# A change to a kernel

A Trainium2 kernel in Tile. Each change is traced through the code before it is run; then its result is given, and at the end why.

## The inputs

From the reference program:

~~~python
D_MODEL = 1024
BATCH = 1
SEQ = 256
DEPTH = 2
D_MIX = D_MODEL
HG_HEADS = 4
HG_DK = 64
HG_DV = 64
HG_QK = HG_HEADS * HG_DK
HG_W = HG_HEADS * HG_DV
GD_HEADS = 4
GD_DK = 128
GD_DV = 128
GD_QK = GD_HEADS * GD_DK
GD_W = GD_HEADS * GD_DV
RG_W = D_MIX - HG_W - GD_W
RG_BLOCKS = 4
RG_BD = RG_W // RG_BLOCKS
RG_C = 8.0
CONV_W = 4
D_FF = 2816
CHUNK = 64
EPS = 1e-6
SPLIT_SIZES = (HG_QK, HG_QK, HG_W, HG_W, GD_QK, GD_QK, GD_W, GD_W, GD_HEADS, GD_HEADS, RG_W, RG_W)
SPLIT_POINTS = tuple(int(p) for p in np.cumsum(SPLIT_SIZES)[:-1])
N_IN = int(sum(SPLIT_SIZES))
DEPTH_2 = 1
PLE_DIM = 256
RET_HEADS = 4
RET_QK_DIM = 256
RET_V_DIM = 512
RET_CHUNK = 128
RET_ROPE_BASE = 10000.0
DIL_GROUPS = ((128, 1), (512, 4), (2048, 16))
DIL_SLOTS = 8
DIL_HEAD_DIM = 64
DIL_BLOCK = 128
ROPE_THETA = 500000.0
ROPE_DIM = DIL_HEAD_DIM // 4
D_FF_2 = 4 * D_MODEL
RET_QK_W = RET_HEADS * RET_QK_DIM
RET_V_W = RET_HEADS * RET_V_DIM
DIL_HEADS = len(DIL_GROUPS) * DIL_SLOTS
def setup_inputs(seed=0):
    out = dict(first_inputs(seed))
    for name, value in second_inputs(seed + 1).items():
        if name != "x":
            out[name + "_2"] = value
    return out
def setup_inputs(seed=0):
    import zlib
    import numpy as np
    out = dict(_drawn_inputs(seed))
    spreads = {}
    factors = {'hg_norm_w': 4.696,
     'gd_norm_w': 3.373,
     'rg_br': 6.645,
     'rg_bi': 4.56,
     'norm_ffn2': 3.65,
     'b_gate_2': 8.0,
     'g_post_mix_2': 4.082,
     'g_pre_mlp_2': 12.963,
     'g_post_mlp_2': 19.656,
     'g_pre_ple_2': 33.549,
     'b_ple_gate_2': 64.0,
     'g_post_ple_2': 25.806}
    for name, (base, spread) in spreads.items():
        noise = np.random.default_rng([zlib.crc32(name.encode()), seed]).standard_normal(out[name].shape)
        drawn = base * np.exp(spread * noise) if base else spread * noise
        out[name] = jnp.asarray(drawn.astype(out[name].dtype))
    for name, factor in factors.items():
        out[name] = (out[name] * factor).astype(out[name].dtype)
    return out
~~~

## The kernel

This version passes the check below. Parts that the changes do not touch are left out, as marked.

~~~python
from contextlib import ExitStack
import numpy as np
import concourse.bass as bass
import concourse.tile as tile
from concourse import mybir
F32 = mybir.dt.float32
F32R = mybir.dt.float32r
I32 = mybir.dt.int32
AF = mybir.ActivationFunctionType
ALU = mybir.AluOpType
AX = mybir.AxisListType
P = 128
S = 256
# ... lines 14 to 17 left out
class Weights:
# ... lines 19 to 22 left out
    def host(self):
        assert self.off == self.size
        return np.concatenate(self.parts)
class Weight:
    def __init__(self, all_, array):
        self.all, self.array = all_, array
# ... lines 29 to 34 left out
class Ctx:
    def __init__(self, tc, stack):
        self.tc = tc
        self.nc = tc.nc
        pool = lambda name, bufs, **k: stack.enter_context(tc.tile_pool(name=name, bufs=bufs, **k))
# ... lines 40 to 44 left out
        self.small = pool("small", 2)
# ... lines 46 to 56 left out
        self.ident = self.const.tile([P, P], F32, name="ident")
        nc.gpsimd.affine_select(self.ident, self.ones, pattern=[[-1, P]], compare_op=ALU.is_equal,
                                fill=0.0, base=0, channel_multiplier=1)
    def nm(self, s):
        self.n += 1
        return f"{s}_{self.n}"
    def wchunk(self, w, k0, nkt, c0, n, room=None):
# ... lines 64 to 69 left out
        nc.scalar.copy(h, raw)
        nc.vector.tensor_tensor(l, raw, h.bitcast(F32), op=ALU.subtract)
# ... lines 72 to 74 left out
    def x_tile(self, name="x", tag=None):
        if tag is None:
            self.nx += 1
            tag = self.xtags[self.nx % len(self.xtags)]
        return self.ps_x.tile([P, 512], F32, tag=tag, name=self.nm(name))
    def w2(self, name="w"):
        return self.w2p.tile([P, 520], F32, tag="w2", name=self.nm(name))[:, :512]
# ... lines 82 to 98 left out
    def mm_tok(self, o, xs, kt0, m, t, wh, wl, a, z):
        nc = self.nc
        tok = slice(t * P, (t + 1) * P)
# ... lines 102 to 107 left out
    def gemm_rows(self, xs, w, nkt, tail, js):
# ... lines 109 to 122 left out
        for t in range(2):
            for ch in range(2):
                for i, g in enumerate(range(ng - tail, ng)):
                    self.mm_tok(outs[ch][t], xs, g * KC, KC, t, *ws[ch][i], g == 0, g == ng - 1)
        return outs
    def gemm_feat(self, xs, w, nkt, c0, n):
# ... lines 129 to 132 left out
        for g in range(0, nkt, KC):
            m = min(KC, nkt - g)
            wh, wl = self.wchunk(w, g * P, m, c0, n)
            for b in range(nb):
                o = outs[b // 2][:, (b % 2) * S:(b % 2 + 1) * S]
                cs = slice(b * P, (b + 1) * P)
# ... lines 139 to 146 left out
    def split(self, h, l, src, scale=None):
        nc = self.nc
        if scale is None:
            nc.scalar.copy(h, src)
            nc.vector.tensor_tensor(l, src, h.bitcast(F32), op=ALU.subtract)
        else:
            nc.scalar.activation(h, src, AF.Copy, scale=scale)
            nc.vector.scalar_tensor_tensor(l, src, scale, h.bitcast(F32), op0=ALU.mult, op1=ALU.subtract)
    def rsqrt(self, out, x, shape, mul=None):
        nc = self.nc
        tl = lambda n: self.small.tile(shape, F32, tag=f"{n}{shape}", name=self.nm(n))
        one = shape == [P, 1]
        y, w, a = tl("rsy"), tl("rsw"), tl("rsa")
        nc.vector.tensor_scalar(y.bitcast(I32), x.bitcast(I32), -0.5, float(0x5f375a86), op0=ALU.mult, op1=ALU.add)
# ... lines 161 to 177 left out
class Stream:
# ... lines 179 to 184 left out
    def norm_T(self, wT, extra=None, by_tok=False):
# ... lines 186 to 194 left out
        if by_tok:
            for t in range(2):
                tok = slice(t * P, (t + 1) * P)
                for half in range(2):
                    ps = c.x_tile("xtr").rearrange("p (a b) -> p a b", a=4)
                    for k in range(4):
                        kt = half * 4 + k
                        nc.tensor.transpose(ps[:, k], self.x[:, t, kt * P:(kt + 1) * P], c.ident)
                    for k in range(4):
                        kt = half * 4 + k
                        c.split(h[:, kt, tok], l[:, kt, tok], ps[:, k], scale=wT[:, kt:kt + 1])
                for half in range(2):
                    squares(half, t)
        else:
            for half in range(2):
                for kp in range(2):
                    ps = c.x_tile("xtr").rearrange("p (a b) -> p a b", a=2)
                    for k2 in range(2):
                        kt = half * 4 + kp * 2 + k2
                        for t in range(2):
                            nc.tensor.transpose(ps[:, k2, t * P:(t + 1) * P], self.x[:, t, kt * P:(kt + 1) * P], c.ident)
                    for k2 in range(2):
                        kt = half * 4 + kp * 2 + k2
                        c.split(h[:, kt], l[:, kt], ps[:, k2], scale=wT[:, kt:kt + 1])
# ... lines 219 to 226 left out
def hidden_T(c, hT, hc, t, f0, n):
    nc = c.nc
    ps = c.x_tile("htr").rearrange("p (a b) -> p a b", a=4)
    nb = n // P
    for b in range(nb):
        nc.tensor.transpose(ps[:, b], hc[:, b * P:(b + 1) * P], c.ident)
# ... lines 233 to 235 left out
    c.split(h[:, k0:k0 + nb, t * P:(t + 1) * P], l[:, k0:k0 + nb, t * P:(t + 1) * P], ps[:, :nb])
def hidden_split(c, hT, hc, f0, nb):
# ... lines 238 to 240 left out
    c.split(h[:, k0:k0 + nb], l[:, k0:k0 + nb], hc)
def ffn(c, st, wT, wg, wu, wd, F):
    nc = c.nc
    xs, r = st.norm_T(wT)
    rbc = r_broadcast(c, r)
    rq = c.small.tile([P, 2], F32, tag="rr", name=c.nm("rr"))
    nc.vector.tensor_scalar(rq, r, 0.25, None, op0=ALU.mult)
    KF = F // P
    hT = [c.hT_tile(j) for j in range((KF + 7) // 8)]
    rb = bc(rbc.unsqueeze(1), [P, 2, S])
    for c0 in range(0, F, 512):
        n = min(512, F - c0)
        g = c.gemm_feat(xs, wg, 8, c0, n)
        gs = []
        for i in range(n // 256):
            gn, th = v2(c.w2("gn"), 2), v2(c.w2("th"), 2)
            nc.vector.tensor_tensor(gn, v2(g[i], 2), rb, op=ALU.mult)
            nc.scalar.activation(th, gn, AF.Tanh, scale=0.5)
            nc.vector.scalar_tensor_tensor(th, th, 1.0, gn, op0=ALU.add, op1=ALU.mult)
            gs.append(th)
        u = c.gemm_feat(xs, wu, 8, c0, n)
        for i in range(n // 256):
            nc.vector.tensor_tensor(gs[i], gs[i], v2(u[i], 2), op=ALU.mult)
            hidden_split(c, hT, gs[i], c0 + 256 * i, 2)
    for c0 in (0, 512):
        o = c.gemm_tok(hT, wd, 0, KF, c0, 512)
        for t in range(2):
# ... lines 268 to 274 stand in the diff
    out = {}
    out["triu"] = (t <= s) * 1.0
# ... lines 277 to 297 stand in the diff
        o += a.shape[1]
    return np.ascontiguousarray(np.concatenate(list(out.values()), 1).astype(np.float32)), layout
CONST_TAB, CONST_LAYOUT = consts_np()
def bc(ap, shape):
    return ap.broadcast_to(list(shape))
def log1p_small(c, out, e, shape):
    nc = c.nc
    z = c.small.tile(shape, F32, tag=f"lz{shape}", name=c.nm("lz"))
    z2 = c.small.tile(shape, F32, tag=f"lz2{shape}", name=c.nm("lz2"))
    a = c.small.tile(shape, F32, tag=f"la{shape}", name=c.nm("la"))
    nc.vector.tensor_scalar(z, e, 2.0, None, op0=ALU.add)
    nc.vector.reciprocal(z, z)
    nc.vector.tensor_tensor(z, z, e, op=ALU.mult)
    nc.vector.tensor_tensor(z2, z, z, op=ALU.mult)
    nc.vector.tensor_scalar(a, z2, 2.0 / 15, 2.0 / 13, op0=ALU.mult, op1=ALU.add)
    for k in (11, 9, 7, 5, 3, 1):
        nc.vector.tensor_tensor(a, a, z2, op=ALU.mult)
        nc.vector.tensor_scalar(a, a, 2.0 / k, None, op0=ALU.add)
    nc.vector.tensor_tensor(out, a, z, op=ALU.mult)
def softplus(c, out, x, shape):
    nc = c.nc
    e = c.small.tile(shape, F32, tag=f"spe{shape}", name=c.nm("spe"))
    l = c.small.tile(shape, F32, tag=f"spl{shape}", name=c.nm("spl"))
    nc.vector.scalar_tensor_tensor(e, x, -1.0, x, op0=ALU.mult, op1=ALU.max)
    nc.scalar.activation(e, e, AF.Exp, scale=-1.0)
# ... lines 323 to 328 left out
class MixParams:
    def __init__(self, c, cols, rows, rg_blocks):
# ... lines 331 to 333 left out
        self.row = c.const.tile([P, 2, 2, 4], F32, name="hrows")
        for i, nme in enumerate(("gd_dt_bias", "gd_a_log")):
            nc.sync.dma_start(self.row[:, i], rows[nme].partition_broadcast(P))
        self.nea = c.const.tile([P, 2, 4], F32, name="nea")
        nc.scalar.activation(self.nea, self.row[:, 1], AF.Exp)
        nc.vector.tensor_scalar(self.nea, self.nea, -1.0, None, op0=ALU.mult)
        self.bd = c.const.tile([P, 2, 2, 2, P], F32, name="bd")
        nc.gpsimd.memset(self.bd, 0.0)
        for L in range(2):
            for gi, nme in enumerate(("rg_wr", "rg_wi")):
                w = rg_blocks[nme]
                for b in range(2):
                    nc.sync.dma_start(self.bd[b * 64:(b + 1) * 64, L, gi, :, b * 64:(b + 1) * 64],
                                      w[L, b::2].rearrange("j i o -> i j o"))
        lam = c.const.tile([P, 4], F32, name="nlam")
        self.sp = c.const.tile([P, 4], F32, name="spl")
        nc.vector.tensor_scalar(lam, self.col["rg_lambda"], -1.0, None, op0=ALU.mult)
        softplus(c, self.sp, lam, [P, 4])
        nc.vector.tensor_scalar(self.sp, self.sp, -4.0, None, op0=ALU.mult)
# ... lines 353 to 361 left out
        for i in range(2):
            nc.vector.tensor_tensor(e[:, 2 * i:2 * i + 2], h[:, 2 * i:2 * i + 2], m, op=ALU.subtract)
        nc.scalar.activation(e, e, AF.Exp)
        nc.vector.tensor_tensor(m, e[:, 0:2], e[:, 2:4], op=ALU.add)
        nc.vector.reciprocal(m, m)
        for i in range(2):
            nc.vector.tensor_tensor(e[:, 2 * i:2 * i + 2], e[:, 2 * i:2 * i + 2], m, op=ALU.mult)
        nc.vector.tensor_tensor(m, e[:, 0:2], e[:, 2:4], op=ALU.add)
        nc.vector.tensor_tensor(self.lb, m, e[:, 0:2], op=ALU.subtract)
        nc.vector.tensor_scalar(self.lbc, self.lb, -0.5, 0.5, op0=ALU.mult, op1=ALU.add)
def load_consts(c, tab):
    t = c.keep.tile([P, CTAB], F32, tag="ctab", name="ctab")[:, :CONST_TAB.shape[1]]
    c.nc.sync.dma_start(t, tab)
    c.K = {n: t[:, o:o + w] for n, (o, w) in CONST_LAYOUT.items()}
    c.K["ident"] = c.ident
    c.seg = c.const.tile([P, 4, P], F32, name="seg")
    c.nc.vector.memset(c.seg, 1.0)
    c.nc.vector.memset(c.seg[:, :, 0:1], 0.0)
def r_broadcast(c, r):
    nc = c.nc
    ps = c.x_tile("rbc")
    for t in range(2):
        dg = c.small.tile([P, P], F32, tag="dg", name=c.nm("dg"))
        nc.vector.tensor_scalar(dg, c.ident, r[:, t:t + 1], None, op0=ALU.mult)
        nc.tensor.matmul(ps[:, t * P:(t + 1) * P], c.ones, dg, start=True, stop=True)
    o = c.small.tile([P, S], F32, tag="rbcs", name=c.nm("rbcs"))
    nc.scalar.copy(o, ps[:, :S])
# ... lines 389 to 395 stand in the diff
        self.w = w_in
        self.xs, self.r = st.norm_T(prm.col["norm_mix"][:, 8 * L:8 * L + 8])
# ... lines 398 to 403 stand in the diff
        self.AT = [sc[0][:, 3], sc[1][:, 0], sc[1][:, 1]]
        self.TT = [sc[1][:, 2], sc[1][:, 3]]
        self.T = [sc[2][:, 0], sc[2][:, 1]]
        self.V = sc[2][:, 2:4]
        self.E = [sc[3][:, i] for i in range(3)]
        rp = [c.rowp.tile([P, D], F32, tag="rowp", name=c.nm("hS")) for _ in range(2)]
        self.S = rp[0].rearrange("p (i t) -> p i t", t=P)
        self.Sx = rp[1][:, :512].rearrange("p (i t) -> p i t", t=P)
        self.Tc = [v2(rp[1][:, i:i + P], 4) for i in range(512, 1024, P)]
        s3 = [c.scratch(w) for w in ("h3", "l3")]
        v3 = lambda t, i, a: t[:, i * 512:(i + 1) * 512].rearrange("p (a b) -> p a b", a=a)
        self.q, self.k, self.cum = (v3(s3[0], i, 2) for i in range(3))
        self.hv, self.hgz = v3(s3[0], 3, 2), v3(s3[1], 0, 2)
        self.sz = s3[1][:, 512:1536].rearrange("p (a b) -> p a b", a=2)
        qb = lambda a: a.rearrange("p (i h t) -> p i h t", i=4, h=2)
        self.qbd = [qb(s3[1][:, 1536:2048]), qb(sc[3][:, 3].rearrange("p a b -> p (a b)"))]
        self.Z, self.og, self.gs = [], [], []
        d = {}
        tok = lambda c0, n: c.gemm_tok(self.xs, self.w, 0, 8, c0, n)
        steps = dict(
            ba=self.proj_ba, gates=self.gates,
            k=lambda: d.update(k=self.conv_feat(1536, 4)),
            v=lambda: d.update(v=self.conv_feat(2048, 8)),
            q=lambda: d.update(q=self.conv_feat(1024, 0)),
            dk=lambda: self.delta_k(d["k"]), solve0=lambda: self.delta_solve(0), solve1=lambda: self.delta_solve(1),
            dv0=lambda: self.delta_v(d["v"], 0), dv1=lambda: self.delta_v(d["v"], 1),
            dq=lambda: self.delta_q(d["q"], d["k"]),
            core0=lambda: self.delta_core(0), core1=lambda: self.delta_core(1),
            both=lambda: setattr(c, "xtags", ("xa", "xb")),
            hg=lambda: self.hg_prep(self.gemm(0, 512)), hgs=self.hg_scores,
            rg=lambda: self.rg(self.gemm(3080, 512)),
            vg=lambda: self.hg_vg(tok(512, 512)), hgo=self.hg_out,
            z=lambda: self.z_gate(tok(2560, 260), 0, 260), dout=self.delta_out,
            out=lambda: self.project(w_out))
        for s in MIX_ORDER:
            steps[s]()
            if s == "solve0":
                c.xtags = ("xb",)
    def project(self, w_out):
        c, st = self.c, self.st
        out = [[c.mm_tile() for _ in range(2)] for _ in range(2)]
        for i, k0 in enumerate((6, 0, 2, 4)):
# ... lines 446 to 455 left out
        ps = c.gemm_tok(self.xs, self.w, 0, 8, 2820, 260)
# ... lines 457 to 460 left out
    def z_gate(self, ps, f0, n):
        c, nc = self.c, self.nc
        for t in range(2):
            th = c.w2("th")[:, :n]
            nc.scalar.activation(th, ps[t][:, :n], AF.Tanh, scale=self.rh[:, t:t + 1])
            nc.vector.scalar_tensor_tensor(self.sz[:, t, f0:f0 + n], th, 1.0, ps[t][:, :n],
                                           op0=ALU.add, op1=ALU.mult)
    def gates(self):
        c, nc, L = self.c, self.nc, self.L
        sh = [P, 2, 4]
        tl = lambda s, n: c.small.tile(s, F32, tag=n, name=c.nm(n))
        x = tl(sh, "gx")
        g = tl(sh, "gg")
        self.beta = tl(sh, "beta")
        for t in range(2):
            nc.vector.tensor_tensor(x[:, t], self.ab[:, t, 4:8], self.prm.row[:, 0, L], op=ALU.add)
        softplus(c, g, x, sh)
        for t in range(2):
            nc.vector.tensor_tensor(g[:, t], g[:, t], self.prm.nea[:, L], op=ALU.mult)
        nc.scalar.activation(self.beta, self.ab[:, :, 0:4], AF.Tanh, scale=0.5)
        nc.vector.tensor_scalar(self.beta, self.beta, 0.5, 0.5, op0=ALU.mult, op1=ALU.add)
        self.g = g
        ps = c.x_tile("cum")
        g8 = g.rearrange("p a b -> p (a b)")
        nc.tensor.matmul(ps[:, 0:8], c.K["triu"], g8, start=True, stop=True)
        nc.tensor.matmul(ps[:, 8:12], c.K["sufs"], g[:, 0], start=True, stop=True)
        self.ncum = tl([P, 12], "ncum")
# ... lines 488 to 498 stand in the diff
            nc.scalar.activation(self.E[t], self.E[t], AF.Exp)
            if t == 1:
                for h in range(4):
                    nc.scalar.activation(self.E[2][:, h], ps[:, h], AF.Exp, bias=self.ncum[:, 8 + h:9 + h])
    def conv_feat(self, c0, blk):
        c, nc = self.c, self.nc
        ps = self.gemm(c0, 512)
        o = c.big("cv")[:, :1024].rearrange("p (b t) -> p b t", b=4)
        w = self.prm.col["gd_conv"][:, self.L * 48:(self.L + 1) * 48]
        for i in range(2):
            xp = c.w2p.tile([P, 520], F32, tag="w2", name=c.nm("xp"))[:, :518].rearrange("p (b t) -> p b t", b=2)
            nc.gpsimd.memset(xp[:, :, 0:3], 0.0)
            nc.vector.tensor_tensor(xp[:, :, 3:259], v2(ps[i], 2), bc(self.rbc.unsqueeze(1), [P, 2, S]), op=ALU.mult)
            wc = lambda tap: w[:, (blk + b) * 4 + tap:(blk + b) * 4 + tap + 1]
            for b2 in range(2):
                b = 2 * i + b2
                nc.scalar.activation(o[:, b], xp[:, b2, 0:S], AF.Copy, scale=wc(0))
            for b2 in range(2):
                b = 2 * i + b2
                for tap in range(1, 4):
                    nc.vector.scalar_tensor_tensor(o[:, b], xp[:, b2, tap:tap + S], wc(tap), o[:, b], op0=ALU.mult, op1=ALU.add)
        for i in range(2):
            th = v2(c.w2("th"), 2)
            nc.scalar.activation(th, o[:, 2 * i:2 * i + 2], AF.Tanh, scale=0.5)
            nc.vector.scalar_tensor_tensor(o[:, 2 * i:2 * i + 2], th, 1.0, o[:, 2 * i:2 * i + 2], op0=ALU.add, op1=ALU.mult)
        return o
    def lengths(self, src):
        c, nc = self.c, self.nc
        ps = c.x_tile("ssl")
# ... lines 528 to 536 left out
    def scores(self, k, src, i):
        c, nc = self.c, self.nc
        sb, tb = self.BLOCKS[i]
        ps = v2(c.x_tile("dS"), 4)
# ... lines 541 to 543 left out
    def delta_k(self, k):
        c, nc = self.c, self.nc
        tl = lambda n: c.small.tile([P, 2, 4], F32, tag=n, name=c.nm(n))
        ps = self.lengths(k)
# ... lines 548 to 554 left out
        for i in range(3):
            for h in range(4):
                nc.scalar.activation(self.E[i][:, h], self.E[i][:, h], AF.Copy, scale=cs[:, self.BLOCKS[i][0], h:h + 1])
            nc.vector.tensor_tensor(self.LT[i], self.scores(k, k, i), self.E[i], op=ALU.mult)
    def delta_v(self, v, t):
        c, nc = self.c, self.nc
        ps = v2(c.x_tile("vT"), 4)
        for h in range(4):
            nc.tensor.transpose(ps[:, h], v[:, h, t * P:(t + 1) * P], c.ident)
        for h in range(4):
            nc.scalar.activation(self.V[:, t, h], ps[:, h], AF.Copy, scale=self.vs[:, t, h:h + 1])
    def delta_q(self, q, k):
        c, nc = self.c, self.nc
        self.qe = c.small.tile([P, 2, 4], F32, tag="qe", name=c.nm("qe"))
        nc.vector.tensor_scalar(self.qe, self.lengths(q), 128 * EPS, 512 * EPS * EPS, op0=ALU.mult, op1=ALU.add)
        for i in range(3):
            nc.vector.tensor_tensor(self.AT[i], self.scores(k, q, i), self.E[i], op=ALU.mult)
    def delta_solve(self, t):
        c, nc, K = self.c, self.nc, self.c.K
        h4 = lambda a: bc(a.unsqueeze(1), [P, 4, a.shape[1]])
        mi = lambda n: K[n].bitcast(I32)
        qd = lambda q: slice(32 * q, 32 * q + 32)
        f = lambda a: a.rearrange("p h t -> p (h t)")
        bank = c.x_tile("sv", "xa")
        ps4 = lambda half, w: bank[:, 256 * half:256 * half + 4 * w].rearrange("p (h w) -> p h w", h=4)
        TTc, Tc = self.Tc[2 * t:2 * t + 2]
        T, TT, LT = self.T[t], self.TT[t], self.LT[t]
# ... lines 582 to 596 stand in the diff
            pm = TT if b in (4, 16) else T
            nc.scalar.copy(pm, h4(c.ident))
            q4 = lambda a: a.rearrange("p h (q w) -> p h q w", q=4)
            nc.vector.copy_predicated(q4(pm), q4(h4(mi(f"m{b}"))), bc(ps.unsqueeze(2), [P, 4, 4, 32]))
            pq = ps4(1, 32)
            mm4(pq, pm, TTc)
            nc.vector.transpose(f(Tc), f(pq))
            nc.scalar.copy(TTc, pq)
        ps = ps4(0, 32)
        mm4(ps, LT32, Tc)
# ... lines 607 to 629 stand in the diff
    def delta_core(self, t):
        c, nc = self.c, self.nc
        if t == 1:
            ps = v2(c.x_tile("LZ"), 4)
            for h in range(4):
                nc.tensor.matmul(ps[:, h], self.LT[2][:, h], self.Z[0][:, h], start=True, stop=True)
            nc.vector.tensor_tensor(self.V[:, 1], self.V[:, 1], ps, op=ALU.subtract)
        ps = v2(c.x_tile("Zp"), 4)
        for h in range(4):
            nc.tensor.matmul(ps[:, h], self.TT[t][:, h], self.V[:, t, h], start=True, stop=True)
        z = self.T[t]
        nc.scalar.copy(z, ps)
        self.Z.append(z)
        po = v2(c.x_tile("og"), 4)
        for h in range(4):
            if t == 0:
                nc.tensor.matmul(po[:, h], self.AT[0][:, h], self.Z[0][:, h], start=True, stop=True)
            else:
                nc.tensor.matmul(po[:, h], self.AT[2][:, h], self.Z[0][:, h], start=True, stop=False)
                nc.tensor.matmul(po[:, h], self.AT[1][:, h], self.Z[1][:, h], start=False, stop=True)
        o = self.TT[t]
        nc.scalar.copy(o, po)
        self.og.append(o)
        self.gs.append(self.head_scale(o, t, 4, P, self.qe[:, t]))
    def delta_out(self):
# ... lines 655 to 663 stand in the diff
        tl = lambda n: c.small.tile([P, H], F32, tag=n, name=c.nm(n), bufs=4)
        sq = v2(c.w2("sqo")[:, :H * dv], H)
        nc.scalar.activation(sq, po, AF.Square)
        ms, rs = tl("hms"), tl("hrs")
        nc.vector.tensor_reduce(ms, sq, axis=AX.X, op=ALU.add)
        nc.vector.scalar_tensor_tensor(ms, ms, 1.0 / dv, e, op0=ALU.mult, op1=ALU.add)
        c.rsqrt(rs, ms, [P, H], self.rh[:, t:t + 1])
        return rs
    def y_T(self, yt, t, k0, nb, w):
        c, nc = self.c, self.nc
        ps = v2(c.x_tile("yT"), 4)
        flat = yt.rearrange("p a b -> p (a b)")
        for b in range(nb):
            nc.tensor.transpose(ps[:, b], flat[:, b * P:(b + 1) * P], c.ident)
        tok = slice(t * P, (t + 1) * P)
        c.split(self.y[0][:, k0:k0 + nb, tok], self.y[1][:, k0:k0 + nb, tok], ps[:, :nb], scale=w)
    def hg_prep(self, ps):
        c, nc, L = self.c, self.nc, self.L
        rb = bc(self.rbc.unsqueeze(1), [P, 2, S])
        x = v2(c.w2("hx"), 2)
        e = v2(c.w2("he"), 2)
        th = v2(c.w2("th"), 2)
        nc.vector.tensor_tensor(x, v2(ps[1], 2), rb, op=ALU.mult)
        nc.scalar.activation(th, x, AF.Tanh, scale=0.5)
        for j in range(2):
            if L == 0:
                nc.vector.tensor_scalar(self.k[:, j], th[:, j], -0.5, 0.5, op0=ALU.mult, op1=ALU.add)
            else:
                nc.vector.tensor_scalar(self.k[:, j], th[:, j], -1.0, 1.0, op0=ALU.mult, op1=ALU.add)
                nc.vector.tensor_scalar(self.k[:, j], self.k[:, j], self.prm.lbc[:, j:j + 1], None, op0=ALU.mult)
        nc.vector.tensor_scalar(x, x, -43.0, None, op0=ALU.max)
        nc.scalar.activation(e, x, AF.Exp, scale=-1.0)
        lf = v2(c.w2("lf"), 2)
        if L == 0:
            nc.scalar.activation(lf, e, AF.Ln, bias=1.0)
            nc.vector.tensor_scalar(lf, lf, -1.0, None, op0=ALU.mult)
        else:
            l0 = v2(c.w2("l0"), 2)
            for j in range(2):
                nc.scalar.activation(l0[:, j], e[:, j], AF.Ln, bias=1.0, scale=self.prm.lb[:, j:j + 1])
            nc.scalar.activation(lf, e, AF.Ln, bias=1.0)
            nc.vector.tensor_tensor(lf, l0, lf, op=ALU.subtract)
        f = lambda a: a.rearrange("p a b -> p (a b)")
        nc.vector.tensor_tensor_scan(f(self.cum), f(c.seg), f(lf), 0.0, op0=ALU.mult, op1=ALU.add)
        qx = v2(c.w2("qx"), 2)
        th = v2(c.w2("th"), 2)
        nc.vector.tensor_tensor(qx, v2(ps[0], 2), rb, op=ALU.mult)
        nc.scalar.activation(th, qx, AF.Tanh, scale=0.5)
        nc.vector.scalar_tensor_tensor(self.q, th, 1.0, qx, op0=ALU.add, op1=ALU.mult)
# ... lines 713 to 739 stand in the diff
        nc.scalar.activation(A, A, AF.Exp)
        nc.vector.tensor_tensor(B[:, :, P:], A[:, :, P:], q[:, :, P:], op=ALU.mult)
        nc.vector.tensor_tensor(B[:, :, :P], A[:, :, :P], k[:, :, :P], op=ALU.mult)
        for par in range(2):
            pp = slice(par * 64, par * 64 + 64)
            ps = v2(c.x_tile("hS"), 4)
            for j in range(2):
                nc.tensor.matmul(ps[:, j], B[pp, j, :P], B[pp, j, P:], start=True, stop=True)
# ... lines 748 to 776 stand in the diff
        sq = v2(c.w2("sqh"), 8)
        pos = []
        for t in range(2):
            po = c.x_tile("oh")[:, :256]
            for h in range(4):
                j, par = h // 2, h % 2
                o = po[:, h * 64:(h + 1) * 64]
                vs = slice(h * 64, (h + 1) * 64)
                if t == 1:
                    nc.tensor.matmul(o, self.Sx[:, 2 * par + j], self.hv[:, 0, vs], start=True, stop=False)
                nc.tensor.matmul(o, self.S[:, (2 * j + t) * 2 + par], self.hv[:, t, vs], start=t == 0, stop=True)
            nc.scalar.activation(sq[:, 4 * t:4 * t + 4], v2(po, 4), AF.Square)
            pos.append(po)
        ms, rs = tl("hgm"), tl("hgr")
        nc.vector.tensor_reduce(ms.rearrange("p t h -> p (t h)"), sq, axis=AX.X, op=ALU.add)
        nc.vector.tensor_scalar(ms, ms, 1.0 / 64, EPS, op0=ALU.mult, op1=ALU.add)
        c.rsqrt(rs, ms, [P, 2, 4])
        nc.vector.tensor_tensor(rs, rs, bc(self.rh.unsqueeze(2), [P, 2, 4]), op=ALU.mult)
        g = self.hgz.rearrange("p t (h d) -> p (t h) d", h=4)
        nc.vector.tensor_tensor(g, g, bc(rs.rearrange("p t h -> p (t h)").unsqueeze(2), [P, 8, 64]), op=ALU.mult)
        for t in range(2):
            yt = c.w2("yth")[:, :256]
            nc.vector.tensor_tensor(yt, pos[t], self.hgz[:, t], op=ALU.mult)
            self.y_T(v2(yt, 4), t, 0, 2, self.prm.col["hg_norm_w"][:, self.L:self.L + 1])
    def rg(self, ps):
        c, nc, L, prm = self.c, self.nc, self.L, self.prm
        rb = bc(self.rbc.unsqueeze(1), [P, 2, S])
        wk = lambda n: v2(c.w2(n), 2)
        xp = c.w2p.tile([P, 520], F32, tag="w2", name=c.nm("rxp"))[:, :518].rearrange("p (b t) -> p b t", b=2)
# ... lines 806 to 818 left out
        for gi in range(2):
            pg = v2(c.x_tile("rgg"), 2)
            o = wk(f"rth{gi}")
            for b in range(2):
                nc.tensor.matmul(pg[:, b], prm.bd[:, L, gi, b], xc[:, b], start=True, stop=True)
                nc.scalar.activation(o[:, b], pg[:, b], AF.Tanh, scale=0.5,
# ... lines 825 to 827 left out
        for b in range(2):
            nc.vector.tensor_scalar(la[:, b], la[:, b], 1.0, prm.sp[:, 2 * L + b:2 * L + b + 1], op0=ALU.add, op1=ALU.mult)
        a, tl = wk("ra"), wk("rtl")
        nc.scalar.activation(a, la, AF.Exp)
# ... lines 832 to 835 left out
        nc.scalar.activation(m, m, AF.Sqrt, scale=-1.0)
# ... lines 837 to 845 left out
        nc.scalar.activation(g2, g2, AF.Tanh, scale=0.7978845608028654)
        nc.vector.scalar_tensor_tensor(g2, g2, 1.0, gx, op0=ALU.add, op1=ALU.mult)
        nc.vector.scalar_tensor_tensor(g2, g2, 0.5, hs, op0=ALU.mult, op1=ALU.mult)
        c.split(self.y[0][:, 6:8], self.y[1][:, 6:8], g2)
RH, RDK, RDV = 4, 256, 512
def tab2_np():
    f32 = np.float32
    s = np.arange(P)[:, None]
    t = np.arange(S)[None, :]
    lg = np.log1p(-(2.0 ** (-5.0 - np.arange(RH))))
    parts = {}
    for h in range(RH):
        d = t - s
        parts[f"dec{h}"] = np.where(d >= 0, np.exp(np.maximum(d, 0) * lg[h]), 0.0) * RDK ** -0.5
    q = np.arange(P)[:, None]
    for g, (w, dl) in enumerate(((128, 1), (512, 4), (2048, 16))):
        d = (q + P) - t
        ok = (d >= 0) & (d % dl == 0) & (d <= w)
        parts[f"msk{g}"] = np.where(ok, 0.0, -1e30)
    half = RDK // 2
    inv = 1.0 / 10000.0 ** np.linspace(0.0, 1.0, half)
    parts["invf"] = inv[:, None]
    fr = 500000.0 ** (-np.arange(0, 16, 2) / 16)
    parts["dfr"] = np.broadcast_to(fr[None, :], (P, 8))
# ... lines 870 to 873 left out
    return np.ascontiguousarray(np.concatenate(list(parts.values()), 1).astype(f32)), layout
# ... lines 875 to 892 left out
class Rope:
    def __init__(self, c, pos_row, pos_col, invf, dfr):
        nc = c.nc
        pi = c.w2("posi").bitcast(I32)[:, :S]
# ... lines 897 to 903 left out
        ci = c.small.tile([P, 2], I32, name="posc")
# ... lines 905 to 917 left out
class Block2:
# ... lines 919 to 928 left out
    def enter(self):
# ... lines 930 to 934 left out
        def second(half, t):
            j = c.w2("xw")
            cs = slice(half * 512, (half + 1) * 512)
# ... lines 938 to 973 left out
    def dil_proj(self):
        c, nc = self.c, self.nc
        sc = [c.scratch(w) for w in ("h2", "l2", "h3", "l3")]
        vw = lambda t, i: t[:, i * 1024:(i + 1) * 1024].rearrange("p (a b) -> p a b", a=4)
        self.qT = [vw(sc[0], 0), vw(sc[0], 1), vw(sc[1], 0)]
        self.kT = [vw(sc[1], 1), vw(sc[2], 0), vw(sc[2], 1)]
        self.dya = sc[3]
        self.dv = []
        for g in range(3):
            for c0, dst, rs in ((6144, self.qT, self.r8), (7680, self.kT, self.r)):
                ps = c.gemm_tok(self.xs, self.a["w_in_2"], 0, 8, c0 + g * 512, 512)
                for t in range(2):
                    x = c.w2("aq")
                    nc.scalar.activation(x, ps[t], AF.Copy, scale=rs[:, t:t + 1])
# ... lines 988 to 991 left out
                    cb = bc(self.rope.dcos[:, 8 * t:8 * t + 8].unsqueeze(1), [P, 8, 8])
                    sb = bc(self.rope.dsin[:, 8 * t:8 * t + 8].unsqueeze(1), [P, 8, 8])
# ... lines 994 to 997 left out
                    nc.vector.tensor_tensor(x1, ro(0), ro(1), op=ALU.subtract)
                    nc.vector.tensor_tensor(x2, ro(2), ro(3), op=ALU.add)
                    pt = v2(c.x_tile("qkT"), 4)
                    for j in range(4):
                        nc.tensor.transpose(pt[:, j], x[:, j * P:(j + 1) * P], c.ident)
                    nc.scalar.copy(dst[g][:, :, t * P:(t + 1) * P], pt)
            ps = c.gemm_tok(self.xs, self.a["w_in_2"], 0, 8, 9216 + g * 512, 512)
            v = c.big("dv")[:, :1024].rearrange("p (t f) -> p t f", t=2)
            for t in range(2):
                nc.scalar.activation(v[:, t], ps[t], AF.Copy, scale=self.r[:, t:t + 1])
            self.dv.append(v)
    def dil_attend(self):
# ... lines 1010 to 1013 left out
        at = [r[:, i * 384:(i + 1) * 384] for r in room for i in range(2)]
        for slot in range(8):
            sp, par = slot // 2, slot % 2
            pp = slice(par * 64, par * 64 + 64)
            mx = sm([P, 3, 2], "dmx")
            sc = []
            for g in range(3):
                ps = c.x_tile("dsc", "xb")
                q, k = self.qT[g][pp, sp], self.kT[g][pp, sp]
# ... lines 1023 to 1025 left out
                for t, cs in ((0, slice(0, P)), (1, slice(P, P + S))):
                    nc.vector.tensor_tensor_reduce(s[:, cs], ps[:, cs], self.tab[f"msk{g}"][:, (1 - t) * P:], 1.0, -3e38,
                                                   op0=ALU.add, op1=ALU.max, accum_out=mx[:, g, t:t + 1])
                sc.append(s)
# ... lines 1030 to 1035 left out
            for g in range(3):
                s = sc[g]
                for t, cs in ((0, slice(0, P)), (1, slice(P, P + S))):
                    nc.scalar.activation(s[:, cs], s[:, cs], AF.Exp, bias=nm[:, t:t + 1], accum_out=sums[:, g, t:t + 1])
                pt = c.x_tile("dpT", "xb")
                for j in range(3):
                    nc.tensor.transpose(pt[:, j * P:(j + 1) * P], s[:, j * P:(j + 1) * P], c.ident)
                w = at[3 + g]
                nc.scalar.copy(w, pt[:, :384])
# ... lines 1045 to 1049 left out
            vs = slice(slot * 64, slot * 64 + 64)
            po = v2(c.x_tile("pv", "xb")[:, :P], 2)
# ... lines 1052 to 1059 left out
    def dil_T(self):
        c, nc = self.c, self.nc
        self.yb = c.hT_tile(2)
        for t in range(2):
            pt = v2(c.x_tile("ybT"), 4)
            for j in range(4):
                nc.tensor.transpose(pt[:, j], self.ya[t][:, j * P:(j + 1) * P], c.ident)
            tok = slice(t * P, (t + 1) * P)
            c.split(self.yb[0][:, 0:4, tok], self.yb[1][:, 0:4, tok], pt)
    def rot_feat(self, c0):
        c, nc = self.c, self.nc
        ps = c.gemm_feat(self.xs, self.a["w_in_2"], 8, c0, 512)
        out = []
        for i in range(2):
# ... lines 1074 to 1076 left out
            nc.vector.tensor_tensor(a, p, bc(self.cosr.unsqueeze(1), [P, 2, S]), op=ALU.mult)
            nc.vector.tensor_tensor(b, p, bc(self.sinr.unsqueeze(1), [P, 2, S]), op=ALU.mult)
            nc.vector.tensor_tensor(o[:, 0], a[:, 0], b[:, 1], op=ALU.subtract)
# ... lines 1080 to 1082 left out
    def retain(self, h, q, k):
        c, nc = self.c, self.nc
        w = self.a["w_in_2"]
        ps = c.x_tile("rS")
# ... lines 1087 to 1095 left out
        for t in range(2):
            nc.scalar.activation(v[t], pv[t], AF.Copy, scale=self.r[:, t:t + 1])
        pg = c.gemm_tok(self.xs, w, 0, 8, 4096 + h * 512, 512)
        gt = []
        for t in range(2):
            g = c.w2("rg")
            nc.scalar.activation(g, pg[t], AF.Tanh, scale=self.rh[:, t:t + 1])
            nc.vector.scalar_tensor_tensor(g, g, 1.0, pg[t], op0=ALU.add, op1=ALU.mult)
            gt.append(g)
        for t in range(2):
            po = c.x_tile("ry")
# ... lines 1107 to 1119 left out
    def combine(self):
# ... lines 1121 to 1123 left out
        for ch in range(2):
            cs = slice(ch * 512, (ch + 1) * 512)
            th = []
            for i, c0 in enumerate((10752, 11776)):
                pg = c.gemm_tok(self.xs, self.a["w_in_2"], 0, 8, c0 + ch * 512, 512)
                for t in range(2):
                    g = c.w2("cg")
                    nc.vector.scalar_tensor_tensor(g, pg[t], self.r[:, t:t + 1], bg[i][:, cs], op0=ALU.mult, op1=ALU.add)
                    nc.scalar.activation(g, g, AF.Tanh, scale=0.5)
# ... lines 1133 to 1146 left out
        ps = c.gemm_rows(mT, self.a["w_o_2"], 8, 3, (0, 1, 2))
# ... lines 1148 to 1187 left out
        ps = c.gemm_rows(hT, self.a["w_down_2"], 32, 3, (0, 1, 2))
        self.ple_in()
        self.post(ps, gp, r2)
    def ple_in(self):
        c, nc = self.c, self.nc
        pt = c.x_tile("pT")
# ... lines 1194 to 1196 left out
        for k in range(2):
            for t in range(2):
                nc.tensor.transpose(pt[:, k * S + t * P:k * S + (t + 1) * P],
                                    pin[:, t * S + k * P:t * S + (k + 1) * P], c.ident)
        c.split(pT[:, 0:2], pT[:, 2:4], v2(pt, 2))
        self.es = [c.big("pe") for _ in range(2)]
        for ch in range(2):
            pe = c.gemm_tok((pT[:, 0:2], pT[:, 2:4]), self.a["w_ple_in_2"], 0, 2, ch * 512, 512,
                            outs=[c.x_tile("pe") for _ in range(2)])
            for t in range(2):
                nc.scalar.copy(self.es[t][:, ch * 512:(ch + 1) * 512], pe[t])
    def ple(self):
# ... lines 1209 to 1214 left out
        for t in range(2):
            vs = []
            for ch in range(2):
                cs = slice(ch * 512, (ch + 1) * 512)
                g = c.w2("pg")
                nc.vector.scalar_tensor_tensor(g, pg[ch][t], r[:, t:t + 1], bp[:, cs], op0=ALU.mult, op1=ALU.add)
                nc.scalar.activation(g, g, AF.Tanh, scale=0.5)
# ... lines 1222 to 1230 left out
            for ch in range(2):
                cs = slice(ch * 512, (ch + 1) * 512)
                nc.vector.scalar_tensor_tensor(vs[ch], vs[ch], rp, st.x[:, t, cs], op0=ALU.mult, op1=ALU.add)
                nc.sync.dma_start(self.a["out"][t * P:(t + 1) * P, cs], vs[ch])
def _cols(a, lead):
    a = np.asarray(a)
    a = a.reshape(a.shape[:-1] + (-1, 128))
    return np.moveaxis(a, -1, 0)
def pack_cols(inp):
# ... lines 1240 to 1242 left out
    parts["hg_norm_w"] = _cols(np.concatenate([inp["hg_norm_w"]] * 2, axis=-1), 1)
    parts["gd_conv"] = np.moveaxis(_cols(inp["gd_conv_w"], 2), 2, 3)
    parts["rg_conv"] = np.moveaxis(_cols(inp["rg_conv_w"], 2), 2, 3)
# ... lines 1246 to 1254 left out
    return np.ascontiguousarray(np.concatenate(arrs, axis=1)), layout
def block_kernel(tc, a, layout):
    with ExitStack() as stack:
        c = Ctx(tc, stack)
# ... lines 1259 to 1279 left out
def kernel(**inputs):
    import concourse.bacc as bacc
    from concourse.bass_utils import run_bass_kernel_spmd
    inp = {n: np.asarray(v) for n, v in inputs.items()}
    col, layout = pack_cols(inp)
    pos = inp["positions_2"].reshape(1, S)
    host = {"x": inp["x"][0], "col": col, "tab": CONST_TAB, "tab2": TAB2, "pos_row": pos,
            "pos_col": pos.reshape(2, P).T, "p_2": inp["p_2"][0, 0], "b_gate_2": inp["b_gate_2"][0]}
# ... lines 1288 to 1293 left out
    for n, v in host.items():
        v = np.ascontiguousarray(v)
# ... lines 1296 to 1308 left out
    return np.asarray(r.results[0]["out_0"]).reshape(1, S, D)
~~~

## The check

Each version is built for the chip and then run in the instruction-level simulator with its race detector on. The run must end, and the outputs must be finite and agree with the reference within bounds. A version can fail by a data race, a semaphore race, a deadlock, NaN or inf, wrong values, a read of memory that it has not written, or a refusal by the build. The simulator fills memory that was never written with NaN and refuses most reads of bytes that still belong to an earlier tile. Tile gives a tile its slot at its first write; tiles of one tag take their slots in the order in which the code first writes them, while other ready work may be reordered; a deadlock over slots is found when the kernel is built. The race detector takes semaphore waits and drains, with what follows from them, as order. Queue order serves between TensorE's matmuls and transposes, except in the row-tile case below; on another engine it does not order a compute instruction's write after an earlier compute instruction's read, whatever the distance. It also counts as data races, when nothing orders them, two engines on one PSUM bank and 32-partition quadrant, reads included; two matmuls from different row tiles of one tiling mode into one bank and quadrant; and two Pool instructions in which different Q7 cores both read or both write the same 16 partitions, the cores being counted from each operand's start partition. A wait on an engine's compute instruction covers its earlier compute instructions. Most reads of SBUF or PSUM bytes last written under another tensor's name are refused, padding included.

## Change 1, to the kernel above

~~~diff
--- before.py
+++ after.py
@@ -268,7 +268,7 @@
             xx = st.x[:, t, c0:c0 + 512]
             nc.vector.scalar_tensor_tensor(xx, o[t], rq[:, t:t + 1], xx, op0=ALU.mult, op1=ALU.add)
 CTAB = 1804
-LEVELS = (64, 32, 16, 8, 4, 2, 1)
+LEVELS = (64, 32, 16, 8, 4)
 def consts_np():
     i = np.arange(P)
     t, s = i[:, None], i[None, :]
@@ -277,21 +277,19 @@
     out["sufs"] = (t > s) * 1.0
     out["negm"] = np.where(t > s, -1e30, 0.0)
     own = lambda a: np.stack([a[r, 32 * (r // 32):32 * (r // 32) + 32] for r in range(P)])
-    for b in LEVELS:
+    for b in (16, 8, 4, 2, 1):
         m = (t // (2 * b) == s // (2 * b)) & ((t // b) % 2 == 1) & ((s // b) % 2 == 0)
         odd = np.nonzero((i // b) % 2)[0]
-        out[f"mc{b}"] = m[odd].T * 1.0
-        if b in (32, 64):
-            out[f"mt{b}"] = m.T * -1.0
-        elif b > 1:
+        if b in LEVELS:
+            out[f"mc{b}"] = m[odd].T * 1.0
+        if b > 1:
             out[f"m{b}"] = m * 1.0
         else:
             out["mto1"] = own(m.T * 1.0)
-    out["bd"] = (t // 32 == s // 32) * -1.0
+    out["g4"] = ((t // 4 == s // 4) & (t >= s)).T * 1.0
     out["io"] = own(np.eye(P))
     out["q4"] = (i[:, None] // 32 == np.arange(4)) * 1.0
     out["q2"] = (i[:, None] // 32 % 2 == np.arange(2)) * 1.0
-    out["hind"] = np.stack([(i < 64) * 1.0, (i >= 64) * 1.0], 1)
     layout, o = {}, 0
     for n, a in out.items():
         layout[n] = (o, a.shape[1])
@@ -389,7 +387,7 @@
     return o
 def v2(ap, a):
     return ap.rearrange("p (a b) -> p a b", a=a)
-MIX_ORDER = "rg ba k gates dk solve0 hg vg hgs v solve1 hgo both dv1 q dv0 dq core0 core1 z dout out".split()
+MIX_ORDER = "rg ba k gates dk solve0 hg vg hgs v solve1 hgo both dv1 q dv0 dq z core0 core1 dout out".split()
 class Mixer:
     def __init__(self, c, st, prm, w_in, w_out, L):
         self.c, self.nc, self.st, self.prm, self.L = c, c.nc, st, prm, L
@@ -398,6 +396,8 @@
         self.rbc = r_broadcast(c, self.r)
         self.rh = c.small.tile([P, 2], F32, tag="rh", name=c.nm("rh"))
         c.nc.vector.tensor_scalar(self.rh, self.r, 0.5, None, op0=ALU.mult)
+        self.r16 = c.small.tile([P, 2], F32, tag="r16", name=c.nm("r16"))
+        c.nc.vector.tensor_scalar(self.r16, self.r, 1.0 / 16, None, op0=ALU.mult)
         self.y = c.hT_tile(0)
         sc = [c.scratch(w).rearrange("p (n h t) -> p n h t", h=4, t=P) for w in ("h1", "l1", "h2", "l2")]
         self.LT = [sc[0][:, i] for i in range(3)]
@@ -488,11 +488,9 @@
         nc.vector.tensor_scalar(self.ncum[:, 0:8], ps[:, 0:8], -1.0, None, op0=ALU.mult)
         nc.vector.tensor_copy(self.ncum[:, 8:12], ps[:, 8:12])
         for t in range(2):
-            gb = v2(c.w2("gb")[:, :4 * P], 4)
-            nc.vector.tensor_copy(gb, bc(g[:, t].unsqueeze(2), [P, 4, P]))
             ps = v2(c.x_tile("cumrow"), 4)
             for h in range(4):
-                nc.tensor.matmul(ps[:, h], gb[:, h], c.K["triu"], start=True, stop=True)
+                nc.tensor.matmul(ps[:, h], bc(g[:, t, h:h + 1], [P, P]), c.K["triu"], start=True, stop=True)
             for h in range(4):
                 nc.vector.scalar_tensor_tensor(self.E[t][:, h], ps[:, h], self.ncum[:, 4 * t + h:4 * t + h + 1],
                                                c.K["negm"], op0=ALU.add, op1=ALU.min)
@@ -582,15 +580,20 @@
         def mm4(o, lhsT, rhs):
             for h in range(4):
                 nc.tensor.matmul(o[:, h], lhsT[:, h], rhs[:, h], start=True, stop=True)
+        def neg(o, i):
+            nc.scalar.activation(o, i, AF.Copy, scale=-1.0)
         LTb, LT32 = (c.ret.tile([P, 4, P], F32, tag="rot", name=c.nm("LTm")) for _ in range(2))
         T64, TT64 = (v2(T[:, i:i + 2].rearrange("p a b -> p (a b)"), 4) for i in (0, 2))
-        nc.vector.tensor_tensor(LTb, LT, h4(K["bd"]), op=ALU.mult)
+        nc.gpsimd.memset(LTb, 0.0)
+        nc.gpsimd.memset(LT32, 0.0)
+        for q in range(4):
+            neg(LTb[qd(q), :, qd(q)], LT[qd(q), :, qd(q)])
         nc.gpsimd.tensor_copy(TTc, h4(K["io"]))
         for q in range(4):
             nc.vector.copy_predicated(TTc[qd(q)], h4(mi("mto1"))[qd(q)], LTb[qd(q), :, qd(q)])
         nc.vector.transpose(f(Tc), f(TTc))
-        nc.vector.tensor_tensor(LT32, LT, h4(K["mt32"]), op=ALU.mult)
-        nc.vector.tensor_tensor(LT, LT, h4(K["mt64"]), op=ALU.mult)
+        for q in (0, 2):
+            neg(LT32[qd(q), :, qd(q + 1)], LT[qd(q), :, qd(q + 1)])
         for b in (2, 4, 8, 16):
             ps = ps4(0, 32)
             mm4(ps, LTb, Tc)
@@ -607,23 +610,23 @@
         PF = LTb
         nc.gpsimd.memset(PF, 0.0)
         for q in (1, 3):
-            nc.vector.tensor_copy(PF[qd(q), :, qd(q - 1)], ps[qd(q)])
+            nc.scalar.copy(PF[qd(q), :, qd(q - 1)], ps[qd(q)])
         pq = ps4(1, 32)
         mm4(pq, PF, TTc)
         for q in range(4):
             nc.scalar.activation(TT[:, :, qd(q)], TTc, AF.Copy, scale=K["q4"][:, q:q + 1])
         for q in range(2):
-            nc.vector.tensor_scalar(T64[:, :, qd(q)], Tc, K["q2"][:, q:q + 1], None, op0=ALU.mult)
-            nc.vector.tensor_scalar(TT64[:, :, qd(q)], TTc, K["q2"][:, q:q + 1], None, op0=ALU.mult)
+            nc.scalar.activation(T64[:, :, qd(q)], Tc, AF.Copy, scale=K["q2"][:, q:q + 1])
+            nc.scalar.activation(TT64[:, :, qd(q)], TTc, AF.Copy, scale=K["q2"][:, q:q + 1])
         for q in (0, 2):
             nc.vector.transpose(T64[qd(q + 1), :, 0:32], pq[qd(q)])
             nc.scalar.copy(TT[qd(q), :, qd(q + 1)], pq[qd(q)])
-        nc.vector.tensor_copy(TT64[qd(2), :, 32:64], pq[qd(2)])
+        nc.scalar.copy(TT64[qd(2), :, 32:64], pq[qd(2)])
         ps = ps4(0, 64)
-        mm4(ps, LT, T64)
+        mm4(ps, LT[0:64], T64[0:64])
         PF = LT32
         nc.gpsimd.memset(PF, 0.0)
-        nc.vector.tensor_copy(PF[64:, :, 0:64], ps[64:])
+        neg(PF[64:, :, 0:64], ps[64:])
         pq = ps4(1, 64)
         mm4(pq, PF, TT64)
         nc.scalar.copy(TT[0:64, :, 64:], pq[0:64])
@@ -655,9 +658,8 @@
         c, nc = self.c, self.nc
         for t in range(2):
             yt, sz = v2(c.w2("yt"), 4), v2(self.sz[:, t], 4)
-            for h in range(4):
-                nc.vector.scalar_tensor_tensor(yt[:, h], self.og[t][:, h], self.gs[t][:, h:h + 1], sz[:, h],
-                                               op0=ALU.mult, op1=ALU.mult)
+            nc.vector.tensor_tensor(yt, self.og[t], sz, op=ALU.mult)
+            nc.vector.tensor_tensor(yt, yt, bc(self.gs[t].unsqueeze(2), [P, 4, P]), op=ALU.mult)
             self.y_T(yt, t, 2, 4, self.prm.col["gd_norm_w"][:, self.L:self.L + 1])
     def head_scale(self, po, t, H, dv, e):
         c, nc = self.c, self.nc
@@ -713,27 +715,18 @@
     def hg_vg(self, ps):
         c, nc = self.c, self.nc
         for t in range(2):
-            nc.vector.tensor_scalar(self.hv[:, t], ps[t][:, :256], self.r[:, t:t + 1], 1.0 / 16, op0=ALU.mult, op1=ALU.mult)
+            nc.scalar.activation(self.hv[:, t], ps[t][:, :256], AF.Copy, scale=self.r16[:, t:t + 1])
             th = c.w2("th")[:, :256]
             nc.scalar.activation(th, ps[t][:, 256:], AF.Tanh, scale=self.rh[:, t:t + 1])
             nc.vector.scalar_tensor_tensor(self.hgz[:, t], th, 1.0, ps[t][:, 256:], op0=ALU.add, op1=ALU.mult)
     def hg_scores(self):
         c, nc = self.c, self.nc
         q, k, cum = self.q, self.k, self.cum
-        fl = lambda a: a.rearrange("p a b -> p (a b)")
         S = self.S
+        qd = lambda x: slice(32 * x, 32 * x + 32)
         nc.gpsimd.memset(S, 0.0)
         for z in self.qbd:
             nc.gpsimd.memset(z, 0.0)
-        qk = v2(c.w2("hqk"), 2)
-        nc.vector.tensor_tensor(qk, q, k, op=ALU.mult)
-        pd = c.x_tile("hd")
-        for j in range(2):
-            for t in range(2):
-                i = 2 * j + t
-                nc.tensor.matmul(pd[:, 2 * i:2 * i + 2], qk[:, j, t * P:(t + 1) * P], c.K["hind"], start=True, stop=True)
-        nc.vector.copy_predicated(S, bc(c.K["ident"].bitcast(I32).unsqueeze(1), [P, 8, P]),
-                                  bc(pd[:, :8].unsqueeze(2), [P, 8, P]))
         A, B = v2(c.w2("hA"), 2), v2(c.w2("hB"), 2)
         nc.gpsimd.tensor_copy(A[:, :, P:], cum[:, :, P:])
         nc.vector.tensor_tensor(A[:, :, :P], bc(cum[:, :, P - 1:P], [P, 2, P]), cum[:, :, :P], op=ALU.subtract)
@@ -748,29 +741,48 @@
             nc.scalar.copy(self.Sx[:, 2 * par:2 * par + 2], ps[:, 0:2])
         for lv, b in enumerate(LEVELS):
             n = P // (2 * b)
-            A, B, Q = v2(c.w2("hA"), 2), v2(c.w2("hB"), 2), self.qbd[lv % 2]
+            A = v2(c.w2("hA"), 2)
             f = lambda a: a.rearrange("p j (n two b) -> p (j n) two b", two=2, b=b)
             Av, cv = f(A), f(cum)
             ref = bc(cv[:, :, 0, b - 1:b], [P, 4 * n, b])
             nc.vector.tensor_tensor(Av[:, :, 1], cv[:, :, 1], ref, op=ALU.subtract)
             nc.vector.tensor_tensor(Av[:, :, 0], ref, cv[:, :, 0], op=ALU.subtract)
             nc.scalar.activation(A, A, AF.Exp)
-            nc.vector.tensor_tensor(B, A, k, op=ALU.mult)
+            nc.vector.tensor_tensor(Av[:, :, 0], Av[:, :, 0], f(k)[:, :, 0], op=ALU.mult)
+            Q = self.qbd[lv % 2]
             g = lambda a: a.rearrange("p j (t n two b) -> p (j t) n two b", t=2, two=2, b=b)
             for par in range(2):
                 pp = slice(par * 64, par * 64 + 64)
                 o = Q[pp, :, par].rearrange("p i (n b) -> p i n b", b=b)
                 nc.vector.tensor_tensor(o, g(A)[pp, :, :, 1], g(q)[pp, :, :, 1], op=ALU.mult)
-            ps = c.x_tile("hS").rearrange("p (i t) -> p i t", i=4)
-            for j in range(2):
-                for t in range(2):
-                    i = 2 * j + t
-                    nc.tensor.matmul(ps[:, i], B[:, j, t * P:(t + 1) * P], Q[:, i].rearrange("p h t -> p (h t)"),
-                                     start=True, stop=True)
-            nc.vector.copy_predicated(
-                S.rearrange("p i (n two b) -> p i n two b", two=2, b=b)[:, :, :, 1],
-                bc(c.K[f"mc{b}"].bitcast(I32).rearrange("p (n b) -> p n b", b=b).unsqueeze(1), [P, 8, n, b]),
-                ps.rearrange("p i (h n b) -> p (i h) n b", h=2, b=b))
+            ps = c.x_tile("hS").rearrange("p (i t) -> p i t", i=8)
+            for i in range(4):
+                nc.tensor.matmul(ps[:, 2 * i:2 * i + 2].rearrange("p h t -> p (h t)"), A[:, i // 2, (i % 2) * P:(i % 2 + 1) * P],
+                                 Q[:, i].rearrange("p h t -> p (h t)"), start=True, stop=True)
+            if b >= 32:
+                for i in range(n):
+                    sp = slice(2 * b * i, 2 * b * i + b)
+                    nc.scalar.copy(S[sp, :, 2 * b * i + b:2 * b * (i + 1)], ps[sp, :, b * i:b * (i + 1)])
+            else:
+                nc.vector.copy_predicated(
+                    S.rearrange("p i (n two b) -> p i n two b", two=2, b=b)[:, :, :, 1],
+                    bc(c.K[f"mc{b}"].bitcast(I32).rearrange("p (n b) -> p n b", b=b).unsqueeze(1), [P, 8, n, b]),
+                    ps.rearrange("p i (n b) -> p i n b", b=b))
+        A, B, C, Q = (v2(c.w2(n), 2) for n in ("hA", "hB", "hC", "hQ"))
+        f4 = lambda a: a.rearrange("p j (n b) -> p (j n) b", b=4)
+        nc.vector.tensor_tensor(f4(A), f4(cum), bc(f4(cum)[:, :, 1:2], [P, P, 4]), op=ALU.subtract)
+        nc.scalar.activation(C, A, AF.Exp)
+        nc.scalar.activation(B, A, AF.Exp, scale=-1.0)
+        nc.vector.tensor_tensor(B, B, k, op=ALU.mult)
+        nc.vector.tensor_tensor(Q, C, q, op=ALU.mult)
+        for par in range(2):
+            pp = slice(par * 64, par * 64 + 64)
+            ps = v2(c.x_tile("hS"), 4)
+            for i in range(4):
+                tt = slice((i % 2) * P, (i % 2 + 1) * P)
+                nc.tensor.matmul(ps[:, i], B[pp, i // 2, tt], Q[pp, i // 2, tt], start=True, stop=True)
+            nc.vector.copy_predicated(S.rearrange("p (i h) t -> p i h t", h=2)[:, :, par],
+                                      bc(c.K["g4"].bitcast(I32).unsqueeze(1), [P, 4, P]), ps)
     def hg_out(self):
         c, nc = self.c, self.nc
         tl = lambda n: c.small.tile([P, 2, 4], F32, tag=n, name=c.nm(n))
~~~

### Trace

1. Hunks in order.
- a. `LEVELS` loses 2 and 1.
- b. The table drops `mt64`, `mt32`, `bd`, `hind` and several `mc`, and adds `g4`.
- c. `z` moves before `core0`.
- d. New tile `r16`.
- e. The `cumrow` lhsT becomes a broadcast of `g`.
- f. `LTb` and `LT32` are built by Pool memset plus ScalarE `neg`.
- g. Copies move to ScalarE; `mm4(ps, LT[0:64], T64[0:64])`.
- h. `delta_out` uses two `tensor_tensor`.
- i. `hv` is written by ScalarE.
- j. The diagonal block of `hg_scores` goes, `B` merges into `A`, levels 64 and 32 use block copies, and a 4-token tail is added.

2. Table (a, b). The loop runs b = 16, 8, 4, 2, 1. It gives `mc16`, `mc8`, `mc4`, used when b < 32; `m16` to `m2`, read by `mi(f"m{b}")` for b in (2, 4, 8, 16); and `mto1`. Widths: 3×128 + 3×64 + 4×128 + 32 + 128 + 32 + 4 + 2 = 1286, under `CTAB = 1804`. No printed line reads a dropped name. `g4[r, c]` is set for the same group of 4 with c ≥ r. `mc` uses the same orientation, with the key on the partition and the query on the column.

3. Order and `r16` (c, d, i). `z_gate` reads `xs` and `rh`, and writes `self.sz[:, t, 0:260]` in `s3[1][:, 512:1536]`. `delta_core` touches `LT`, `V`, `T`, `TT` and `AT`, none of them there. `gemm_tok`'s output pool is left out. `r16` is written in `__init__` before `hg_vg`. Both readers of `ps[t]` that were on two engines are now on ScalarE, with VectorE last, and Tile serialises the bank.

4. Broadcast lhsT (e). `bc(g[:, t, h:h + 1], [P, P])` has dim 0 on the partitions and a step of 0 along the free dim. Its values equal the old `gb[:, h]`. On a zero step in an fp32 stationary operand, the Trainium skill does not say; its column-step range for fast weight load concerns non-fp32 weights. No printed rule refuses it, so this is a possible build refusal and not a shown one.

5. Delta solve (f, g).
- `bd` was −1 on the diagonal 32-blocks. A memset of 0 plus `neg` on the four `qd(q), qd(q)` blocks gives the same `LTb`.
- `mt32` covered rows 0:32 × columns 32:64 and rows 64:96 × columns 96:128, which is q = 0, 2 with `qd(q + 1)`.
- `mt64` covered rows 0:64 × columns 64:128 with sign −1. The new product contracts rows 0:64 of unmasked `LT`. On output partitions 64:128 it equals the old product with the sign flipped, and `neg(PF[64:, :, 0:64], ps[64:])` restores the sign. Partitions 0:64 of `ps` are not read.
- Bank `sv` now takes a K = 64 matmul among K = 128 ones. The next matmul waits on `PF`, which waits on `ps`; the K = 64 one waits on `T64`, written from `pq`. All four h use the row tile at partition 0.
- Each ScalarE operand starts at 0, 32, 64 or 96 and spans 32 or 64 partitions.

6. `delta_out` (h). `og × sz × gs` in another order, with shapes [P, 4, 128]. Both inputs start at partition 0, so only rounding changes.

7. Level loop (j). `Av[:, :, 0]` is multiplied by k, and `Q` reads only half 1, so the two uses do not meet. Odd columns of `A` as lhsT hold exp values ≤ 1 and land on partitions that are masked or not copied. `ps` is [P, 8, 64]; i = 0 writes columns 0:128 and i = 3 writes 384:512, each index being 2i + h as in `S`.
- b = 64, n = 1: `S[0:64, :, 64:128]` ← `ps[0:64, :, 0:64]`.
- b = 32, i = 0: `S[0:32, :, 32:64]` ← `ps[0:32, :, 0:32]`.
- b = 32, i = 1: `S[64:96, :, 96:128]` ← `ps[64:96, :, 32:64]`.
These match the old masks, and the memset of `S` stays.

8. Tail, structure. Within a group, B × Q gives exp(cum_t − cum_s) k q for t ≥ s. That covers the diagonal and old levels 2 and 1. `S` viewed as (i, h) with h = `par` matches `(2 * j + t) * 2 + par` in `hg_out`. par 0 and 1 are different row tiles, each with its own `x_tile`. With `xtags = ("xb",)` a reused slot waits for the release of the earlier tile. Four `w2` tiles are live together; the pool's `bufs` is left out, and `hg_prep` already holds `x`, `e`, `lf` and `l0` at once.

9. Tail, range. Do the exponents still stay ≤ 0? They do not. `A = cum − cum[1]`, and `cum` falls with t.
- For `C = exp(A)`: position 0 has exponent |lf_1|.
- For `B = exp(−A)`: position 2 has |lf_2|, and position 3 has |lf_2| + |lf_3|.
`nc.vector.tensor_scalar(x, x, -43.0, None, op0=ALU.max)` bounds |lf| near 43, so the largest exponent is 86, under the fp32 limit of about 88.7. With k ≤ 1, `B` is finite, and `Q` is at most e^43 × |q|.

10. Masked products. The matmul forms all 128 × 128 pairs, including s at position 3 against t at position 0. The exponent there is a sum of three |lf|, at worst 129, which would give inf in `ps`. Inf needs three values of x averaging near −30. Here x is a projection of the RMS-normalised stream, and the `factors` list scales neither `norm_mix` nor `w_in`. The draw of those weights is left out. With x of order a few units the sums stay far below 88.

11. Accuracy of kept pairs. The Trainium skill, "ScalarE: Activation LUTs", gives exp an error of up to about 187 ULP over [−10, 10]. Two such factors give a relative error near 4e-5, the same order as the old levels, which also multiplied two exps. Only the diagonal loses its exact q·k.

12. Weighing. The masks, signs and indices of steps 2, 5, 7 and 8 agree with the old code, and no access was found unordered or unwritten. The first risk met is the zero-step lhsT of step 4 at build time, possible but not shown. The riskiest new access at run time is `nc.scalar.activation(B, A, AF.Exp, scale=-1.0)`, closed by the clamp `nc.vector.tensor_scalar(x, x, -43.0, None, op0=ALU.max)`. Overflow in masked products needs inputs that the printed factors do not produce. The forecast is a pass.

Verdict before the run: it passes the check (chance of passing: 66 in 100).

### Result

The version passed the check. It also gave the right result on a Trainium2 chip.

## Why change 1 passed

A near version failed with a data race:

~~~text
PsumBankConflict: PSUM bank conflict (core 0): PE WRITE(hS_460_3114) and the earlier PE WRITE(hS_460_3114) both use PSUM bank 4, partitions 0-31, and nothing orders them: the earlier instruction is PE instruction #1814 and engine PE is only synchronized with PE instructions through #1800. PSUM collision: two Tensor Engine matmuls from different row tiles (stationary operands at SBUF partitions 0 and 64, tiling mode 64x128) write the same PSUM bank quadrant (partitions 0-127 and 0-127) without ordering. The PE array runs different row tiles of one tiling mode concurrently; on trn2 this is NRT error 1004 (PSUM_COLLISION) at 4 or more fp32 columns per matmul and silently wrong sums at 1-2 colum [cut]
~~~

From that version to this one (the hunks that bear on the fault; 2 others are left out):

~~~diff
--- before.py
+++ after.py
@@ -736,24 +740,24 @@
                 nc.tensor.matmul(ps[:, j], B[pp, j, :P], B[pp, j, P:], start=True, stop=True)
             nc.scalar.copy(self.Sx[:, 2 * par:2 * par + 2], ps[:, 0:2])
-        for b in LEVELS:
+        for lv, b in enumerate(LEVELS):
             n = P // (2 * b)
-            A, B = v2(c.w2("hA"), 2), v2(c.w2("hB"), 2)
+            A = v2(c.w2("hA"), 2)
             f = lambda a: a.rearrange("p j (n two b) -> p (j n) two b", two=2, b=b)
-            Av, Bv, cv = f(A), f(B), f(cum)
+            Av, cv = f(A), f(cum)
             ref = bc(cv[:, :, 0, b - 1:b], [P, 4 * n, b])
             nc.vector.tensor_tensor(Av[:, :, 1], cv[:, :, 1], ref, op=ALU.subtract)
             nc.vector.tensor_tensor(Av[:, :, 0], ref, cv[:, :, 0], op=ALU.subtract)
             nc.scalar.activation(A, A, AF.Exp)
-            nc.vector.tensor_tensor(Bv[:, :, 0], Av[:, :, 0], f(k)[:, :, 0], op=ALU.mult)
-            nc.vector.tensor_tensor(Bv[:, :, 1], Av[:, :, 1], f(q)[:, :, 1], op=ALU.mult)
+            nc.vector.tensor_tensor(Av[:, :, 0], Av[:, :, 0], f(k)[:, :, 0], op=ALU.mult)
+            Q = self.qbd[lv % 2]
+            g = lambda a: a.rearrange("p j (t n two b) -> p (j t) n two b", t=2, two=2, b=b)
+            for par in range(2):
+                pp = slice(par * 64, par * 64 + 64)
+                o = Q[pp, :, par].rearrange("p i (n b) -> p i n b", b=b)
+                nc.vector.tensor_tensor(o, g(A)[pp, :, :, 1], g(q)[pp, :, :, 1], op=ALU.mult)
             ps = c.x_tile("hS").rearrange("p (i t) -> p i t", i=8)
-            for j in range(2):
-                for t in range(2):
-                    for par in range(2):
-                        pp = slice(par * 64, par * 64 + 64)
-                        Bt = B[pp, j, t * P:(t + 1) * P]
-                        nc.tensor.matmul(ps[:, (2 * j + t) * 2 + par].rearrange("p (n b) -> p n b", b=b), Bt,
-                                         Bt.rearrange("p (n two b) -> p n two b", two=2, b=b)[:, :, 1],
-                                         start=True, stop=True)
+            for i in range(4):
+                nc.tensor.matmul(ps[:, 2 * i:2 * i + 2].rearrange("p h t -> p (h t)"), A[:, i // 2, (i % 2) * P:(i % 2 + 1) * P],
+                                 Q[:, i].rearrange("p h t -> p (h t)"), start=True, stop=True)
             if b >= 32:
                 for i in range(n):
@@ -772,12 +776,12 @@
         nc.vector.tensor_tensor(B, B, k, op=ALU.mult)
         nc.vector.tensor_tensor(Q, C, q, op=ALU.mult)
-        for j in range(2):
+        for par in range(2):
+            pp = slice(par * 64, par * 64 + 64)
             ps = v2(c.x_tile("hS"), 4)
-            for t in range(2):
-                for par in range(2):
-                    pp = slice(par * 64, par * 64 + 64)
-                    tt = slice(t * P, (t + 1) * P)
-                    nc.tensor.matmul(ps[:, 2 * t + par], B[pp, j, tt], Q[pp, j, tt], start=True, stop=True)
-            nc.vector.copy_predicated(S[:, 4 * j:4 * j + 4], bc(c.K["g4"].bitcast(I32).unsqueeze(1), [P, 4, P]), ps)
+            for i in range(4):
+                tt = slice((i % 2) * P, (i % 2 + 1) * P)
+                nc.tensor.matmul(ps[:, i], B[pp, i // 2, tt], Q[pp, i // 2, tt], start=True, stop=True)
+            nc.vector.copy_predicated(S.rearrange("p (i h) t -> p i h t", h=2)[:, :, par],
+                                      bc(c.K["g4"].bitcast(I32).unsqueeze(1), [P, 4, P]), ps)
     def hg_out(self):
         c, nc = self.c, self.nc
~~~

The weak spot is the 4-token tail of `hg_scores`. Its matmuls contract only 64 partitions, `B[pp, i // 2, tt]`, so `par` = 0 and `par` = 1 are different row tiles. The Trainium skill, "PSUM — Partial Sum Buffer", states that different row tiles may not access one bank at the same time. The message states the same rule.

The tail holds because `ps = v2(c.x_tile("hS"), 4)` stands inside `for par in range(2):`. Each bank then takes four matmuls from one row tile. A reused slot waits for the `copy_predicated` that reads the earlier tile. The `Sx` matmuls are protected by the same placement.

The level loop avoids row tiles altogether. `A[:, i // 2, ...]` spans all 128 partitions, and the zeroed `self.qbd` keeps the two heads apart.

The near version looped `par` inside one `hS` tile, in both the level loop and the tail. This matches the message: two PE writes to `hS_460_3114`, with stationary operands at partitions 0 and 64. The message does not name the loop. The level loop is the likely one, as it is issued first.

The tail's exponents turn positive, and `ALU.max` at `-43.0` keeps `B` finite. Pairs outside `g4` could overflow for strongly negative gates (not run).

The trace in hindsight. Two steps hold false statements, without effect on the verdict. Step 5 says that each ScalarE operand spans 32 or 64 partitions, but the new `nc.scalar.activation(T64[:, :, qd(q)], Tc, ...)` and its `TT64` twin span all 128. Step 8 counts four `w2` tiles live together and compares them with `hg_prep`. The comparison fails, since `hg_prep` last reads `x` in the `Exp` that writes `e`, before `l0` and `lf` are written. Step 8 also decided it, noting that par 0 and 1 are different row tiles, "each with its own `x_tile`". Step 12 ranked the `Exp` with `scale=-1.0` as riskiest, while the near version broke on the row-tile bank rule.

The result settles step 4: the zero-step lhsT `bc(g[:, t, h:h + 1], [P, P])` built and gave the right result on the chip. It also settles that step 8's `w2` tiles fit their pool, and steps 10 and 11 for these inputs only.

Step 3 rested on the left-out pool of `gemm_tok`, step 8 on the left-out `bufs`, and step 10 on a guess about the size of x.

To carry over. When a change adds matmuls whose operands are partition slices such as `B[pp, ...]` starting at 0 and 64, check that each row tile gets its own PSUM tile, allocated inside the loop over the slice. An alternative is one 128-partition contraction against a zero-padded operand.
